# Score and softmax stage of the differential attention: row-tiled float32r score matmuls, fused mask and row extremum, one four-bank score tile, merged softmax scalars

A Trainium2 kernel in Tile, reviewed for correctness before it was run.

## The reference

~~~python
import math
import jax, jax.numpy as jnp
from jax import lax
import numpy as np
D_MODEL = 1024
BATCH = 1
SEQ = 1024
DEPTH = 2
N_MIXERS = 2
N_GLA = (DEPTH + 1) // 2
N_DIFF = DEPTH // 2
GLA_HEADS = 4
GLA_DK = D_MODEL // 2
GLA_DV = D_MODEL
GLA_HK = GLA_DK // GLA_HEADS
GLA_HV = GLA_DV // GLA_HEADS
GLA_GATE_RANK = 16
GLA_TAU = 16.0
GLA_CHUNK = 64
DIFF_HEADS = 8
DIFF_HEAD_DIM = D_MODEL // (2 * DIFF_HEADS)
Q_BLOCK = 128
D_FF = -(-8 * D_MODEL // (3 * 256)) * 256
NORM_EPS = 1e-6
SUBLN_EPS = 1e-5
kernel_name = "hybrid_gla_diffattn_swiglu"
def rmsnorm(x, g, eps=NORM_EPS):
    xf = x.astype(jnp.float32)
    y = xf * lax.rsqrt(jnp.mean(xf * xf, axis=-1, keepdims=True) + eps)
    return (y * g.astype(jnp.float32)).astype(x.dtype)
def gla_mixer(h, w_in, w_gate_a, w_gate_b, b_gate, g_norm, w_out):
    B, S, _ = h.shape
    H, HK, HV, C = GLA_HEADS, GLA_HK, GLA_HV, GLA_CHUNK
    N = S // C
    proj = h @ w_in
    q, k, v, r = jnp.split(proj, [GLA_DK, 2 * GLA_DK, 2 * GLA_DK + GLA_DV], axis=-1)
    gk = jax.nn.log_sigmoid(((h @ w_gate_a) @ w_gate_b + b_gate).astype(jnp.float32)) / GLA_TAU
    def to_chunks(t, d):
        return t.reshape(B, N, C, H, d).transpose(1, 0, 3, 2, 4).astype(jnp.float32)
    qc = to_chunks(q, HK) * (HK ** -0.5)
    kc = to_chunks(k, HK)
    vc = to_chunks(v, HV)
    gc = to_chunks(gk, HK)
    causal = jnp.tril(jnp.ones((C, C), dtype=bool))
    def step(state, inp):
        qi, ki, vi, gi = inp
        b = jnp.cumsum(gi, axis=-2)
        o_inter = jnp.einsum('bhck,bhkv->bhcv', qi * jnp.exp(b), state)
        rel = b[:, :, :, None, :] - b[:, :, None, :, :]
        rel = jnp.where(causal[:, :, None], rel, -jnp.inf)
        attn = jnp.einsum('bhik,bhjk,bhijk->bhij', qi, ki, jnp.exp(rel))
        o = o_inter + jnp.einsum('bhij,bhjv->bhiv', attn, vi)
        b_last = b[:, :, -1:, :]
        new_state = (jnp.exp(b_last[:, :, 0, :, None]) * state
                     + jnp.einsum('bhck,bhcv->bhkv', ki * jnp.exp(b_last - b), vi))
        return new_state, o
    state0 = jnp.zeros((B, H, HK, HV), jnp.float32)
    _, o = lax.scan(step, state0, (qc, kc, vc, gc))
    o = o.transpose(1, 0, 3, 2, 4).reshape(B, S, H, HV)
    o = rmsnorm(o, g_norm).astype(h.dtype)
    o = o.reshape(B, S, GLA_DV) * jax.nn.silu(r)
    return o @ w_out
def diff_mixer(h, w_in, lam_q1, lam_k1, lam_q2, lam_k2, g_norm, w_out, lambda_init):
    B, S, _ = h.shape
    H, d = DIFF_HEADS, DIFF_HEAD_DIM
    proj = h @ w_in
    q, k, v = jnp.split(proj, 3, axis=-1)
    q = q.reshape(B, S, H, 2, d).transpose(0, 2, 3, 1, 4)
    k = k.reshape(B, S, H, 2, d).transpose(0, 2, 3, 1, 4)
    v = v.reshape(B, S, H, 2 * d).transpose(0, 2, 1, 3)
    lam = (jnp.exp(jnp.sum(lam_q1.astype(jnp.float32) * lam_k1.astype(jnp.float32)))
           - jnp.exp(jnp.sum(lam_q2.astype(jnp.float32) * lam_k2.astype(jnp.float32)))
           + lambda_init)
    scale = d ** -0.5
    outs = []
    for blk in range(S // Q_BLOCK):
        q0, kend = blk * Q_BLOCK, (blk + 1) * Q_BLOCK
        qb = q[:, :, :, q0:kend]
        kb = k[:, :, :, :kend]
        vb = v[:, :, :kend]
        s = jnp.einsum('bhcqd,bhckd->bhcqk', qb, kb).astype(jnp.float32) * scale
        qpos = q0 + jnp.arange(Q_BLOCK)
        kpos = jnp.arange(kend)
        s = jnp.where(kpos[None, :] <= qpos[:, None], s, -jnp.inf)
        p = jax.nn.softmax(s, axis=-1)
        a = p[:, :, 0] - lam * p[:, :, 1]
        outs.append(jnp.einsum('bhqk,bhkv->bhqv', a.astype(vb.dtype), vb))
    o = jnp.concatenate(outs, axis=2)
    o = rmsnorm(o, g_norm, SUBLN_EPS) * (1.0 - lambda_init)
    o = o.astype(h.dtype).transpose(0, 2, 1, 3).reshape(B, S, H * 2 * d)
    return o @ w_out
def swiglu(h, w_in, w_out):
    gate, up = jnp.split(h @ w_in, 2, axis=-1)
    return (jax.nn.silu(gate) * up) @ w_out
def setup_inputs(seed: int = 0) -> dict:
    key = jax.random.key(seed)
    ks = jax.random.split(key, 20)
    D = D_MODEL
    def w(k, shape, fan_in):
        return jax.random.normal(k, shape, jnp.float32) * fan_in ** -0.5
    def gain(k, shape):
        return 1.0 + 0.02 * jax.random.normal(k, shape, jnp.float32)
    gla_in_w = 2 * GLA_DK + 2 * GLA_DV
    return {
        "x": jax.random.normal(ks[0], (BATCH, SEQ, D), jnp.float32),
        "gla_w_in": w(ks[1], (N_GLA, D, gla_in_w), D),
        "gla_w_gate_a": w(ks[2], (N_GLA, D, GLA_GATE_RANK), D),
        "gla_w_gate_b": w(ks[3], (N_GLA, GLA_GATE_RANK, GLA_DK), GLA_GATE_RANK),
        "gla_b_gate": 0.1 * jax.random.normal(ks[4], (N_GLA, GLA_DK), jnp.float32),
        "gla_norm": gain(ks[5], (N_GLA, GLA_HV)),
        "gla_w_out": w(ks[6], (N_GLA, GLA_DV, D), GLA_DV),
        "diff_w_in": w(ks[7], (N_DIFF, D, 3 * D), D),
        "diff_lam_q1": 0.1 * jax.random.normal(ks[8], (N_DIFF, DIFF_HEAD_DIM), jnp.float32),
        "diff_lam_k1": 0.1 * jax.random.normal(ks[9], (N_DIFF, DIFF_HEAD_DIM), jnp.float32),
        "diff_lam_q2": 0.1 * jax.random.normal(ks[10], (N_DIFF, DIFF_HEAD_DIM), jnp.float32),
        "diff_lam_k2": 0.1 * jax.random.normal(ks[11], (N_DIFF, DIFF_HEAD_DIM), jnp.float32),
        "diff_norm": gain(ks[12], (N_DIFF, 2 * DIFF_HEAD_DIM)),
        "diff_w_out": w(ks[13], (N_DIFF, D, D), D),
        "norm_mixer": gain(ks[14], (DEPTH, D)),
        "norm_ffn": gain(ks[15], (DEPTH, D)),
        "ffn_w_in": w(ks[16], (DEPTH, D, 2 * D_FF), D),
        "ffn_w_out": w(ks[17], (DEPTH, D_FF, D), D_FF),
        "norm_final": gain(ks[18], (D,)),
    }
def reference(x, gla_w_in, gla_w_gate_a, gla_w_gate_b, gla_b_gate, gla_norm, gla_w_out,
              diff_w_in, diff_lam_q1, diff_lam_k1, diff_lam_q2, diff_lam_k2, diff_norm,
              diff_w_out, norm_mixer, norm_ffn, ffn_w_in, ffn_w_out, norm_final):
    for i in range(DEPTH):
        h = rmsnorm(x, norm_mixer[i])
        j = i // N_MIXERS
        if i % N_MIXERS == 0:
            y = gla_mixer(h, gla_w_in[j], gla_w_gate_a[j], gla_w_gate_b[j], gla_b_gate[j],
                          gla_norm[j], gla_w_out[j])
        else:
            lambda_init = 0.8 - 0.6 * math.exp(-0.3 * i)
            y = diff_mixer(h, diff_w_in[j], diff_lam_q1[j], diff_lam_k1[j], diff_lam_q2[j],
                           diff_lam_k2[j], diff_norm[j], diff_w_out[j], lambda_init)
        x = x + y
        x = x + swiglu(rmsnorm(x, norm_ffn[i]), ffn_w_in[i], ffn_w_out[i])
    return rmsnorm(x, norm_final)
_drawn_inputs = setup_inputs
def setup_inputs(seed=0):
    import zlib
    import numpy as np
    out = dict(_drawn_inputs(seed))
    spreads = {}
    factors = {'gla_norm': 3.797,
     'diff_lam_k1': 8.0,
     'diff_lam_q2': 8.0,
     'diff_norm': 6.419,
     'norm_ffn': 2.761,
     'norm_final': 2.902}
    for name, (base, spread) in spreads.items():
        noise = np.random.default_rng([zlib.crc32(name.encode()), seed]).standard_normal(out[name].shape)
        drawn = base * np.exp(spread * noise) if base else spread * noise
        out[name] = __import__('jax').numpy.asarray(drawn.astype(out[name].dtype))
    for name, factor in factors.items():
        out[name] = (out[name] * factor).astype(out[name].dtype)
    return out
~~~

## The kernel before

This version passed the check below.

Parts that the change does not touch are left out, as marked.

~~~python
import math
from contextlib import ExitStack
import concourse.bass as bass
import concourse.tile as tile
from concourse import mybir
from concourse._compat import with_exitstack
F32 = mybir.dt.float32
F32R = mybir.dt.float32r
BF16 = mybir.dt.bfloat16
U8 = mybir.dt.uint8
AF = mybir.ActivationFunctionType
ALU = mybir.AluOpType
AX = mybir.AxisListType
P = 128
S = 1024
D = 1024
KD = D // P
NH = 2
HT = S // NH
GH = 4
CPH = HT // P
DH = 8
DFT = 22
NW = 5
CW = 2 * P
NG = 5
SCRATCH = 1024
LEVELS = (64, 32, 16, 8, 4, 2, 1)
LAMBDA_INIT = 0.8 - 0.6 * math.exp(-0.3 * 1)
def merge(main, filler):
# ... lines 31 to 33 left out
    n, k = len(main), len(filler)
    for i, f in enumerate(main):
        out.append(f)
        upto = (i + 1) * k // n
# ... lines 38 to 44 left out
def trunk_kernel(ctx: ExitStack, tc: tile.TileContext, xT, gin, gv, ga, gb, gout,
                 din, dv, dout, fin, foutc, foutd, vecs, lamv, outT):
    nc = tc.nc
    mm = nc.tensor.matmul
    const = ctx.enter_context(tc.tile_pool(name="const", bufs=1))
    xpool = ctx.enter_context(tc.tile_pool(name="xpool", bufs=1))
    hpool = ctx.enter_context(tc.tile_pool(name="hpool", bufs=1))
    tmp = ctx.enter_context(tc.tile_pool(name="tmp", bufs=2))
    ident = const.tile([P, P], F32, name="ident")
    ones = const.tile([P, P], F32, name="ones")
    onesr = const.tile([P, P], F32R, name="onesr")
    cmask = const.tile([P, P], F32, name="cmask")
    vec = const.tile([P, 48], F32, name="vec")
    neglam = const.tile([P, 1], F32, name="neglam")
    gdiff = const.tile([P, 1], F32, name="gdiff")
    eps6 = const.tile([P, 1], F32, name="eps6")
    eps5 = const.tile([P, 1], F32, name="eps5")
    xt = [[xpool.tile([P, HT], F32, name=f"x{k}_{s}") for s in range(NH)] for k in range(KD)]
    def load_x(s, ks=range(KD)):
        for k in ks:
            nc.sync.dma_start(out=xt[k][s], in_=xT[k * P:(k + 1) * P, s * HT:(s + 1) * HT])
    nc.scalar.dma_start(out=vec, in_=vecs)
    nc.vector.memset(ones, 1.0)
    nc.vector.tensor_copy(out=onesr, in_=ones)
    nc.vector.memset(eps6, 1e-6)
    nc.vector.memset(eps5, 1e-5)
    nc.gpsimd.affine_select(out=ident, in_=ones, pattern=[[-1, P]], base=0, channel_multiplier=1,
                            compare_op=ALU.is_equal, fill=0.0)
    nc.vector.memset(cmask, 0.0)
    nc.gpsimd.affine_select(out=cmask, in_=cmask, pattern=[[-1, P]], base=0, channel_multiplier=1,
                            compare_op=ALU.is_ge, fill=-1e30)
    dots = const.tile([P, 2], F32, name="dots")
    def lam_consts():
        lamb = tmp.tile([P, HT], F32, name="sq", bufs=2)[:, :256].rearrange("p (a b) -> p a b", a=4)
        nc.scalar.dma_start(out=lamb, in_=lamv.partition_broadcast(P))
        pr = tmp.tile([P, HT], F32, name="sq", bufs=2)[:, :128].rearrange("p (a b) -> p a b", a=2)
        for i in range(2):
            nc.vector.tensor_tensor(out=pr[:, i, :], in0=lamb[:, 2 * i, :], in1=lamb[:, 2 * i + 1, :], op=ALU.mult)
        nc.vector.reduce_sum(out=dots, in_=pr, axis=AX.X)
        nc.scalar.activation(out=dots, in_=dots, func=AF.Exp)
        nc.vector.tensor_tensor(out=neglam, in0=dots[:, 1:2], in1=dots[:, 0:1], op=ALU.subtract)
        nc.vector.tensor_scalar(out=neglam, in0=neglam, scalar1=-LAMBDA_INIT, scalar2=None, op0=ALU.add)
        nc.vector.tensor_scalar(out=gdiff, in0=vec[:, 42:43], scalar1=1.0 - LAMBDA_INIT, scalar2=None,
                                op0=ALU.mult)
    wpool = ctx.enter_context(tc.tile_pool(name="wpool", bufs=1))
    dram = ctx.enter_context(tc.tile_pool(name="dram", bufs=1, space=bass.MemoryType.DRAM))
    PS = {}
    def psum(pc, *pools):
        for name, bufs in pools:
            PS[name] = pc.enter_context(tc.tile_pool(name=name, bufs=bufs, space=bass.MemoryType.PSUM,
                                                     reuse_waits="tile"))
    def bank(name="A"):
        return PS[name].tile([P, HT], F32, name=f"ps{name}")
    turn = {"i": 3}
    def raw_w():
        return wpool.tile([P, 1024], F32, name="wraw", bufs=2)
    def w_set(i):
        return [wpool.tile([P, 1024], F32R, name=f"w{i}{c}") for c in "hl"]
    def load_w(src, sub=nc.vector.tensor_tensor):
        raw = raw_w()
        hi, lo = w_set(turn["i"])
        turn["i"] = (turn["i"] + 1) % NW
        nc.sync.dma_start(out=raw, in_=src)
        nc.scalar.copy(out=hi, in_=raw)
        tmp_last["w"] = sub(out=lo, in0=raw, in1=hi.bitcast(F32), op=ALU.subtract).ins
        return hi, lo
    def split(hi, lo, src):
        ins = nc.scalar.copy(out=hi, in_=src)
        nc.vector.tensor_tensor(out=lo, in0=src, in1=hi.bitcast(F32), op=ALU.subtract)
        return ins
    def mm3(ps, ahi, alo, bhi, blo, start, stop):
        mm(ps, ahi, bhi, start=start, stop=False)
        mm(ps, ahi, blo, start=False, stop=False)
        mm(ps, alo, bhi, start=False, stop=stop)
    tmp_last = {}
    def exp_ln_table():
        return tc.keep_in_program_order(nc.scalar.preload_act_table_set("natural_log_exp_and_others"))
    def scratch(name):
        return tmp.tile([P, HT], F32, name=name, bufs=2 if name == "sq" else 1)
    def rstd_of(sqsum, n, eps, pool, rs=None, t=None, c=slice(0, HT), parts=False):
        ps = bank(pool)[:, c]
        sqsum = sqsum[:, c]
        if parts:
            hi = tmp.tile([P, HT], F32R, name="sq", bufs=2)[:, c]
            lo = tmp.tile([P, HT], F32R, name="rs", bufs=1)[:, c]
            nc.scalar.copy(out=hi, in_=sqsum)
            nc.vector.tensor_tensor(out=lo, in0=sqsum, in1=hi.bitcast(F32), op=ALU.subtract)
            mm(ps, onesr, hi, start=True, stop=False)
            mm(ps, onesr, lo, start=False, stop=True)
        else:
            mm(ps, ones, sqsum, start=True, stop=True)
        rs = (rs or scratch("rs"))[:, c]
        rstd_chain(ps, rs, (t or scratch("sq"))[:, c], n, eps)
        return rs
    def rstd_chain(ps, rs, t, n, eps):
        nc.scalar.activation(out=rs, in_=ps, func=AF.Ln, scale=1.0 / n, bias=eps6 if eps == 1e-6 else eps5)
        tmp_last["rs"] = nc.scalar.activation(out=rs, in_=rs, func=AF.Exp, scale=-0.5).ins
        nc.vector.scalar_tensor_tensor(out=t, in0=ps, scalar=n * eps, in1=rs, op0=ALU.add, op1=ALU.mult)
        nc.vector.scalar_tensor_tensor(out=t, in0=t, scalar=-0.5 / n, in1=rs, op0=ALU.mult, op1=ALU.mult)
        nc.vector.scalar_tensor_tensor(out=rs, in0=t, scalar=1.5, in1=rs, op0=ALU.add, op1=ALU.mult)
    def squares(s, ks, acc=None, c=slice(0, HT)):
        for k in ks:
            sq = scratch("sq") if acc else scratch("sqacc")
            nc.scalar.activation(out=sq[:, c], in_=xt[k][s][:, c], func=AF.Square)
            if acc:
                tmp_last["sq"] = nc.vector.tensor_tensor(out=acc[:, c], in0=acc[:, c], in1=sq[:, c], op=ALU.add).ins
            acc = acc or sq
        return acc
    def rms_stats(s, rs=None, pool="A"):
        return rstd_of(squares(s, range(KD)), D, 1e-6, pool, rs)
    hh = [[None] * NH for _ in range(KD)]
    hl = [[None] * NH for _ in range(KD)]
    def norm_h(gcol, s, pool="A", rs=None, ks=range(KD)):
        rs = rs or rms_stats(s, pool=pool)
        for k in ks:
            t = tmp.tile([P, HT], F32, name="sq", bufs=2)
            nc.vector.scalar_tensor_tensor(out=t, in0=xt[k][s], scalar=vec[:, gcol + k:gcol + k + 1],
                                           in1=rs, op0=ALU.mult, op1=ALU.mult)
            hh[k][s] = hpool.tile([P, HT], F32R, name=f"hh{k}_{s}")
            hl[k][s] = hpool.tile([P, HT], F32R, name=f"hl{k}_{s}")
            split(hh[k][s], hl[k][s], t)
    def h_of(s):
        return [hh[k][s] for k in range(KD)], [hl[k][s] for k in range(KD)]
    def proj_half(w, s, ps, ks=range(KD)):
        hi, lo = w
        for k in ks:
            mm3(ps, hi[:, k * P:(k + 1) * P], lo[:, k * P:(k + 1) * P], hh[k][s], hl[k][s],
                k == 0, k == KD - 1)
    def out_half(wts, acts, s, m, ps=None):
        ps = bank() if ps is None else ps
        n = len(wts)
        for i, ((hi, lo), (ah, al)) in enumerate(zip(wts, acts)):
            mm3(ps, hi[:, m * P:(m + 1) * P], lo[:, m * P:(m + 1) * P], ah, al, i == 0, i == n - 1)
        nc.vector.tensor_tensor(out=xt[m][s], in0=xt[m][s], in1=ps, op=ALU.add)
    def first_weights(layer, s):
        w = []
        for i in range(2):
# ... lines 182 to 184 left out
            for j in range(2):
                hi, lo = [hpool.tile([P, HT], F32R, name=f"h{c}{2 * i + j}_{s}") for c in "hl"]
                split(hi, lo, raw[:, j * HT:(j + 1) * HT])
                blk += [(hi[:, o:o + P], lo[:, o:o + P]) for o in range(0, HT, P)]
            w.append(blk)
        return {"g": w[0], "u": w[1]}
    pcA = ExitStack()
    psum(pcA, ("A", 3), ("B", 5))
    with ExitStack() as pc:
        gp = pc.enter_context(tc.tile_pool(name="gp", bufs=1))
        spare = {"s": None, "i": 0}
        def work():
            if spare["s"] is None:
                return gp.tile([P, HT], F32, name="u", bufs=5)
            i = spare["i"] = (spare["i"] + 1) % 20
            if i >= 14:
                return gp.tile([P, HT], F32, name="u", bufs=5)
            return hpool.tile([P, HT], F32, name="u", tag=f"h{'hl'[i % 2]}{i // 2}_{spare['s']}")
        gbt = gp.tile([P, 512], F32R, name="gbt")
        attn = [gp.tile([P, HT], F32, name=f"attn{i}") for i in range(2)]
# ... lines 205 to 212 left out
        def gate1_steps(w, s, ps):
            def one(k):
                for h in (hh[k][s], hl[k][s]):
                    mm(ps, w[:, k * P:(k + 1) * P], h, start=k == 0 and h is hh[k][s],
                       stop=k == KD - 1 and h is hl[k][s])
            return [lambda k=k: one(k) for k in range(KD)]
        scale = {}
        def first_tokens(k):
            x, g = xt[k][0], vec[:, k:k + 1]
            hh[k][0], hl[k][0] = [hpool.tile([P, HT], F32R, name=f"h{c}{k}_0") for c in "hl"]
            nc.scalar.mul(hh[k][0], x, g)
            nc.vector.scalar_tensor_tensor(out=hl[k][0], in0=x, scalar=g, in1=hh[k][0].bitcast(F32), op0=ALU.mult,
                                           op1=ALU.subtract)
            scale["acc"] = squares(0, [k], scale.get("acc"))
        def first_scale():
            acc = scale["acc"]
            ps = bank("B")[:, :CPH]
            for t in range(CPH):
                mm(ps[:, t:t + 1], acc[:, t * P:(t + 1) * P], ones[:, :1], start=True, stop=True)
            scale["row"] = rstd_of(acc, D, 1e-6, "B", hpool.tile([P, HT], F32, name="hl7_1"))
            scale["col"], t = [gp.tile([P, CPH], F32, name=f"scale{i}") for i in range(2)]
            rstd_chain(ps, scale["col"], t, D, 1e-6)
        def scaled(out, ps, s, f=None):
            if s == 0:
                if f is None:
                    nc.vector.tensor_tensor(out=out, in0=ps, in1=scale["row"][:out.shape[0], :], op=ALU.mult)
                else:
                    nc.vector.scalar_tensor_tensor(out=out, in0=ps, scalar=f, in1=scale["row"], op0=ALU.mult,
                                                   op1=ALU.mult)
            elif f is None:
# ... lines 243 to 245 left out
        def load_gate2():
            raw = work()
            sgn = gp.tile([P, 1], F32, name="sgn")
# ... lines 249 to 258 left out
        def gate1_out(s, ps):
            g1[s] = gp.tile([P, HT], F32R, name="g1")
# ... lines 261 to 270 left out
        def build_masks():
            for a in attn:
                nc.gpsimd.memset(a, 0.0)
            for m in LEVELS[2:] + (0,):
# ... lines 275 to 277 left out
                mk = gp.tile([P, n], U8, name=f"mask{m}")
# ... lines 279 to 289 left out
        def qk_out(which, u, ps):
            t = gp.tile([P, HT], F32, name=which, bufs=2)
            scaled(t, ps, u // GH, 128 ** -0.5 if which == "q" else None)
            tl[which, u] = t
        def late_stats():
            scale["late"] = rms_stats(1, hpool.tile([P, HT], F32, name="hh7_1"))
# ... lines 296 to 301 left out
        def qkv_steps(u):
# ... lines 303 to 309 left out
            def vstep(t, c):
                if t == 0:
                    c["w"] = [load_w(gv[h, i]) for i in range(2)]
                if t % 2 == 0:
                    c["ps"] = bank()
                    tl["v", u, t // 2] = gp.tile([P, 2, 256], F32, name=f"v{t // 2}", bufs=2)
# ... lines 316 to 339 left out
        def r_steps(u):
            s, h = divmod(u, GH)
            def rstep(vt):
# ... lines 343 to 345 left out
                t = gp.tile([P, HT], F32, name=f"sr{vt}")
# ... lines 347 to 349 left out
        def unit_steps(u):
# ... lines 351 to 354 left out
            def gate():
# ... lines 356 to 361 left out
                b = tl["b", u] = gp.tile([P, HT], F32, name="b", bufs=2)
# ... lines 363 to 369 left out
            def level(m):
# ... lines 371 to 375 left out
                L = work()
# ... lines 377 to 405 left out
                else:
                    nc.vector.copy_predicated(out=av[:, :, 1, :], mask=w(masks[m]), data=w(ps[:, :256]))
            def diag():
                q, k = tl["q", u], tl["k", u]
                ps = bank("B")
# ... lines 411 to 428 left out
            def qdec():
                eb = work()
                nc.scalar.activation(out=eb, in_=tl["b", u], func=AF.Exp, scale=1.0 / 16.0)
                c["last"] = gp.tile([P, CPH], F32, name="last", bufs=2)
# ... lines 433 to 435 left out
            def state():
                kdT, last = c["kdT"], c["last"]
                for t in range(c["n"]):
# ... lines 439 to 443 left out
                    if t == CPH - 1:
                        st = gp.tile([P, 256], F32, name=f"sth{h}")
                    else:
                        st = gp.tile([P, 256], F32, name="st", bufs=3)
# ... lines 448 to 470 left out
            def norm2():
                acc = tmp.tile([P, HT], F32, name="sqacc", bufs=1)
                sq = tmp.tile([P, HT], F32, name="sq", bufs=2)
# ... lines 474 to 477 left out
                for vt in range(2):
# ... lines 479 to 482 left out
                    oh = gp.tile([P, HT], F32R, name=f"oh{vt}", bufs=2)
                    ol = gp.tile([P, HT], F32R, name=f"ol{vt}", bufs=2)
# ... lines 485 to 536 left out
        NU = NH * GH
# ... lines 538 to 564 left out
    def swiglu(layer, gcol, first_w, last, first=0):
        a, b = first, 1 - first
        KH = KD // 2
        JS = range(KH)
        ND = 2
        tt = nc.vector.tensor_tensor
        with ExitStack() as pc:
            fp = pc.enter_context(tc.tile_pool(name=f"fp{layer}", bufs=1, reuse_waits="tile"))
            acts, W, st, B, c = {}, {0: first_w}, {}, {}, {}
            def ftile(name, shape=HT, dt=F32, bufs=1):
                return fp.tile([P, shape], dt, name=name, bufs=bufs)
# ... lines 576 to 581 left out
            def silu_tile():
                return wpool.tile([P, 1024], F32, name="w3l")[:, :HT]
# ... lines 584 to 591 left out
            def prep_up(f):
# ... lines 593 to 596 left out
                u = wpool.tile([P, 1024], F32R, name="w3h")
# ... lines 598 to 615 left out
            def direct_out(f, s, pg, pu):
                sg = silu_tile()
                nc.scalar.activation(out=sg, in_=pg, func=AF.Silu)
                finish(f, s, sg, pu)
            def prod(ps, f, wn, bn, cont=False):
                for i, ((ah, al), (bh, bl)) in enumerate(zip(W[f][wn], B[bn])):
                    s = i == 0 and not cont
# ... lines 623 to 625 left out
            def p1(f):
# ... lines 627 to 629 left out
                d["p1"] = tmp.tile([P, HT], F32, name="rs", bufs=1)
# ... lines 631 to 701 left out
            stash = [dram.tile([P, 7168 if g < NG else 2048], F32, name=f"stash{layer}_{g}") for g in range(NG + 1)]
            NAMES = ("B11", "T1", "T2", "B22", "B21", "T3", "T4")
            X, SB, blk = {}, {}, {}
            def slots(g):
                ft = lambda ns: [[ftile(f"t{n}{x}{j}", dt=F32R) for x in "hl"] for n in ns for j in JS]
                ht = lambda ks, s: [[hpool.tile([P, HT], F32R, name=f"h{x}{k}_{s}") for x in "hl"] for k in ks]
                if g % 2 == 0:
                    w4 = [wpool.tile([P, 1024], F32R, name=f"w4{x}") for x in "hl"]
# ... lines 710 to 714 left out
            def stash_steps(g):
                def load(names):
                    X.setdefault(g, {})
                    for n in names:
                        X[g][n] = X["slots", g][n]
                        for j in range(2):
                            o = (2 * NAMES.index(n) + j) * HT
                            nc.sync.dma_start(out=X[g][n][j][1].bitcast(F32), in_=stash[g][:, o:o + HT])
                def sp(n, j):
                    def go():
                        hi, lo = X[g][n][j]
# ... lines 726 to 745 left out
            def chunk(g, i, loaded=None):
                raw, sm = loaded or chunk_load(g, i)
                w = SB[g, i] = {}
                def put(names, hi, lo, o, src):
                    n = len(names) * CW
                    ins = split(hi[:, o:o + n], lo[:, o:o + n], src)
# ... lines 752 to 759 left out
                else:
# ... lines 761 to 764 left out
                    put(("S4", "S1"), *[hpool.tile([P, HT], F32R, name=f"h{x}{i}_{b}") for x in "hl"], 0,
                        sm[:, 2 * CW:])
            PR = {1: ("A11", "B11", "u", ((0, a),)), 6: ("S2", "T2", "u", ((0, b),)), 7: ("S3", "T3", "u", ((4, b),)),
                  4: ("A22", "T4", "u", ((4, a),)), 5: ("S1", "T1", "v", ((4, b),)), 3: ("S4", "B22", "v", ((0, b),)),
                  2: ("A12", "B21", "w", ((0, a),))}
            PB = {}
            def oprod(g, i, n, c=slice(0, HT)):
                wn, xn, bk, tg = PR[n]
                cont = n not in (1, 5)
# ... lines 774 to 788 left out
            def direct_weights(half):
                w = [[], []]
                for f in range(2):
                    raw = raw_w()
                    nc.sync.dma_start(out=raw, in_=foutd[layer, f])
                    for mh in range(2):
# ... lines 795 to 797 left out
                        else:
                            t = [hpool.tile([P, HT], F32R, name=f"h{x}{KH + k}_{b}") for x in "hl"]
# ... lines 800 to 802 left out
            def direct_acts(s):
                for j in range(2):
                    if s == a:
                        hi, lo = [hpool.tile([P, HT], F32R, name=f"h{x}{j}_{a}") for x in "hl"]
# ... lines 807 to 809 left out
                    nc.sync.dma_start(out=raw, in_=stash[NG][:, (s == b) * 1024 + j * HT:(s == b) * 1024 + (j + 1) * HT])
                    split(hi, lo, raw)
                    acts[4 * NG + j, s] = hi, lo
            WB = {}
            def direct_outp(w, s, ms):
                for m in ms:
                    ps = bank("B" if s == a and m == 3 or s == a and m > 3 else "A")
                    o = m % 4 * P
                    for j, (hi, lo) in enumerate(w[m // 4]):
                        mm3(ps, hi[:, o:o + P], lo[:, o:o + P], *acts[4 * NG + j, s], j == 0, j == 1)
                    if s == a and m < 4:
                        WB[m] = ps
                    else:
                        tt(out=xt[m][s], in0=xt[m][s], in1=ps, op=ALU.add)
            def t_tiles(n, j):
                if n == 1:
                    return [hpool.tile([P, HT], F32R, name=f"h{x}{j}_{b}") for x in "hl"]
                return [ftile(f"t{n}{x}{j}", dt=F32R) for x in "hl"]
            def whole(t, k):
                tt(out=t, in0=hh[k][a].bitcast(F32), in1=hl[k][a].bitcast(F32), op=ALU.add)
                return t
            def normed(k, t):
                nc.vector.scalar_tensor_tensor(out=t, in0=xt[k][b], scalar=vec[:, gcol + k:gcol + k + 1],
                                               in1=c["rs"], op0=ALU.mult, op1=ALU.mult)
                return t
            def w_temp(i):
                return [wpool.tile([P, 1024], F32, name=f"w{i}{x}") for x in "hl"]
            def norm_b():
                h = {}
                c["t2"] = [t[:, o:o + HT] for t in w_temp(2) for o in (0, HT)]
                for j in JS:
                    h[KH + j] = [hpool.tile([P, HT], F32R, name=f"h{x}{KH + j}_{b}") for x in "hl"]
                    split(*h[KH + j], normed(KH + j, c["t2"][j]))
                c["t3"] = [t[:, o:o + HT] for t in w_temp(4) for o in (0, HT)]
                for j in JS:
                    h[j] = ftile(f"t3h{j}", dt=F32R), ftile(f"t4l{j}", dt=F32R)
                    split(*h[j], normed(j, c["t3"][j]))
                B["B22"] = [h[KH + j] for j in JS]
                return h
            def combos():
                t1 = c["t1"] = [whole(ftile(f"t4h{j}"), j) for j in JS]
                t2, t3 = c["t2"], c["t3"]
                for j in JS:
                    tt(out=t1[j], in0=t3[j], in1=t1[j], op=ALU.subtract)
                    tt(out=t3[j], in0=t2[j], in1=t3[j], op=ALU.subtract)
                    tt(out=t2[j], in0=t2[j], in1=t1[j], op=ALU.subtract)
            def combos4():
                t2 = c["t2"]
                t4 = c["t4"] = [whole(ftile(f"t3l{j}"), KH + j) for j in JS]
                for j in JS:
                    tt(out=t4[j], in0=t4[j], in1=t2[j], op=ALU.subtract)
            def t_split(n):
                B[f"T{n}"] = [t_tiles(n, j) for j in JS]
                for j in JS:
                    split(*B[f"T{n}"][j], c[f"t{n}"][j])
            prep_direct(1)
            h = [(hh[k][a], hl[k][a]) for k in range(KD)]
# ... lines 867 to 870 left out
            h = norm_b()
            with tc.issue_after(tmp_last["rs"]):
                for f in range(ND):
                    direct_out(f, a, *ps[f])
# ... lines 875 to 879 left out
            t_split(2)
            p1(ND)
            p6(ND)
            t_split(1)
            p2(ND)
            with tc.issue_after(tmp_last["p1"]):
                combos4()
                t_split(4)
            p5(ND)
            with tc.issue_after(tmp_last["p1"]):
                t_split(3)
            p4(ND)
            p7(ND)
            p3(ND)
            for f in list(range(ND + 1, DFT - 3)) + [DFT - 2, DFT - 1, DFT - 3]:
                prep_gate(f)
                prep_up(f)
                p1(f)
                p4(f)
                if f == DFT - 3:
# ... lines 900 to 911 left out
            direct_outp(wd, a, range(4))
            with tc.issue_after(tmp_last["p5"]):
                emit(split0[2:4])
                chunk(0, 0, c0)
# ... lines 916 to 926 left out
            for t, g, i, n in order:
                if n == 1:
                    M = 4 * g + i + 1
# ... lines 930 to 944 left out
            wd = direct_weights(b)
            with tc.issue_after(tmp_last["silu"]):
                pre = exp_ln_table()
            with tc.issue_after(pre.ins):
                last(lambda: direct_outp(wd, b, range(KD)),
                     lambda n, *c: [oprod(NG - 1, i, n, *c) for i in range(4)])
    def to_attention(direct, blocks):
        for n in (5, 3):
            blocks(n)
        norm_h(8, 0)
        direct()
    swiglu(0, 16, first0, to_attention)
    pcA.close()
    with ExitStack() as pc:
        turn["i"] = 3
        ap = pc.enter_context(tc.tile_pool(name="ap", bufs=1, reuse_waits="tile"))
        psum(pc, ("S", 2), ("O", 1), ("C", 1), ("A", 2))
        ql = [[ap.tile([P, HT], F32R, name=f"ql{i}_{m}") for m in range(2)] for i in range(2)]
        for i in range(2):
            for m in range(2):
                nc.gpsimd.memset(ql[i][m][64:128, :].bitcast(F32), 0.0)
        tl = {}
        scale = 64 ** -0.5
        def dproj_steps(n):
            cq, ck, cv = {}, {}, {}
            def qstep(s):
                if "w" not in cq:
                    cq["w"] = load_w(din[n])
                ps = bank()
                proj_half(cq["w"], s, ps)
                for m in range(2):
                    src = ps[64 * m:64 * m + 64, :]
                    hi = ap.tile([P, HT], F32R, name=f"qh{m}", bufs=2)
                    nc.scalar.mul(hi[0:64, :], src, scale)
                    nc.scalar.mul(hi[64:128, :], src, scale)
                    nc.vector.scalar_tensor_tensor(out=ql[s][m][0:64, :], in0=src, scalar=scale,
                                                   in1=hi[0:64, :].bitcast(F32), op0=ALU.mult, op1=ALU.subtract)
                    tl["q", n, s, m] = (hi, ql[s][m])
            def kstep(s):
                if "w" not in ck:
                    ck["w"] = load_w(din[DH + n])
                ps = bank()
                proj_half(ck["w"], s, ps)
                for m in range(2):
                    src = ps[64 * m:64 * m + 64, :]
                    kk = ap.tile([P, HT], F32R, name=f"kk{m}", bufs=3)
                    nc.scalar.copy(out=kk[0:64, :], in_=src)
                    nc.vector.tensor_tensor(out=kk[64:128, :], in0=src, in1=kk[0:64, :].bitcast(F32),
                                            op=ALU.subtract)
                    tl["k", n, s, m] = kk
            def vstep(t):
                if t == 0:
                    cv["w"] = [load_w(dv[n // 2, i]) for i in range(2)]
                    tl["v", n // 2] = ap.tile([P, 8, 256], F32, name="vd", bufs=1)
                if t % 2 == 0:
                    cv["ps"] = bank()
                ps = cv["ps"][:, (t % 2) * 256:(t % 2 + 1) * 256]
                s, o = t // CPH, (t % CPH) * P
                for k in range(KD):
# ... lines 1004 to 1007 left out
                if t % 2 == 1:
                    nc.scalar.copy(out=tl["v", n // 2][:, t - 1:t + 1, :].rearrange("p a b -> p (a b)"),
                                   in_=cv["ps"])
            Q = [lambda s=s: qstep(s) for s in range(NH)]
            K = [lambda s=s: kstep(s) for s in range(NH)]
            V = [lambda t=t: vstep(t) for t in range(8)] if n % 2 == 0 else []
            return Q, K, V
        def att_steps(n, s):
            v = n % 2
            c = {}
            def scores(i):
                W = (i + 1) * P
                o = (i % CPH) * P
                sums = []
                for m in range(2):
                    qh, qlo = tl["q", n, s, m]
                    sp = PS["S"].tile([P, S], F32, name="sp")
                    for b in range((W + HT - 1) // HT):
                        w = min(HT, W - b * HT)
                        kk = tl["k", n, b, m]
                        out = sp[:, b * HT:b * HT + w]
                        mm(out, qh[:, o:o + P], kk[:, :w], start=True, stop=False)
                        mm(out, qlo[:, o:o + P], kk[:, :w], start=False, stop=True)
                    diag = sp[:, W - P:W]
                    nc.vector.tensor_tensor(out=diag, in0=diag, in1=cmask, op=ALU.add)
                    mx = ap.tile([P, 1], F32, name="mx", bufs=4)
                    nc.vector.reduce_max(out=mx, in_=sp[:, :W], axis=AX.X, negate=True)
                    p = ap.tile([P, S], F32, name=f"p{m}", bufs=2 - m)
                    sm = ap.tile([P, 1], F32, name="sm", bufs=6)
                    nc.scalar.activation(out=p[:, :W], in_=sp[:, :W], func=AF.Exp, bias=mx,
                                         accum_out=sm)
                    nc.vector.reciprocal(out=sm, in_=sm)
                    if m == 1:
                        nc.vector.tensor_tensor(out=sm, in0=sm, in1=neglam, op=ALU.mult)
                    c["p", i, m] = p
                    sums.append(sm)
                p0, p1 = c["p", i, 0], c["p", i, 1]
                nc.vector.tensor_scalar(out=p0[:, :W], in0=p0[:, :W], scalar1=sums[0], scalar2=None, op0=ALU.mult)
                nc.vector.scalar_tensor_tensor(out=p0[:, :W], in0=p1[:, :W], scalar=sums[1], in1=p0[:, :W],
                                               op0=ALU.mult, op1=ALU.add)
            def values(i):
                o = (i % CPH) * P
                p0 = c["p", i, 0]
                aT = ap.tile([P, S], F32, name="aT", bufs=1)
                for b0 in range(0, i + 1, 4):
                    nb = min(4, i + 1 - b0)
                    tp = bank("C")
                    for j in range(nb):
                        nc.tensor.transpose(tp[:, j * P:(j + 1) * P], p0[:, (b0 + j) * P:(b0 + j + 1) * P], ident)
                    nc.scalar.copy(out=aT[:, b0 * P:(b0 + nb) * P], in_=tp[:, :nb * P])
                if o == 0:
                    c["op"] = bank("O")
                for j in range(i + 1):
                    mm(c["op"][:, o:o + P], tl["v", n // 2][:, j, v * P:(v + 1) * P], aT[:, j * P:(j + 1) * P],
                       start=j == 0, stop=j == i)
            def dnorm():
                if (n, s) == (DH - 1, 0):
                    o, sq, rs, t = [hpool.tile([P, HT], F32, name=f"h{x}_0") for x in ("h4", "l4", "h5", "l5")]
                else:
                    o, rs, t = scratch("sqacc"), None, None
                    sq = scratch("sq")
                nc.scalar.copy(out=o, in_=c["op"])
                nc.scalar.activation(out=sq, in_=o, func=AF.Square)
                rs = rstd_of(sq, 128, 1e-5, "C", rs, t, parts=n < DH - 1)
                nc.vector.scalar_tensor_tensor(out=o, in0=o, scalar=gdiff, in1=rs, op0=ALU.mult, op1=ALU.mult)
                if n == DH - 1:
                    oh, ol = [hpool.tile([P, HT], F32R, name=f"h{x}{7 - s}_0") for x in "hl"]
                else:
                    i = 2 * s + 1 if n == DH - 2 else 2 * (n % 2) + s
                    oh, ol = [ap.tile([P, HT], F32R, name=f"do{x}{i}") for x in "hl"]
                split(oh, ol, o)
                tl["on", n, s] = (oh, ol)
            i0 = s * CPH
            return ([lambda i=i: scores(i) for i in range(i0, i0 + CPH)],
                    [lambda i=i: values(i) for i in range(i0, i0 + CPH)], dnorm)
        def dout_steps(ns, s, wout):
            def one(m):
                for n in ns:
                    if n not in wout:
                        wout[n] = load_w(dout[n * P:(n + 1) * P, :])
                ps = None
                if len(ns) > 2 and m in (2, 3, 4, 5):
                    if m % 2 == 0:
                        wout["ps"] = PS["S"].tile([P, S], F32, name="sp")
                    ps = wout["ps"][:, m % 2 * HT:(m % 2 + 1) * HT]
                out_half([wout[n] for n in ns], [tl["on", n, s] for n in ns], s, m, ps)
            return [lambda m=m: one(m) for m in range(KD)]
        proj = [dproj_steps(n) for n in range(DH)]
        Qs, Ks, Vs = [[pr[i] for pr in proj] for i in range(3)]
        blocks = []
        w = [{} for _ in range(DH)]
        for n in range(0, DH, 2):
            last = n == DH - 2
            if n > 0:
# ... lines 1102 to 1119 left out
        emit([Qs[0][0], Ks[0][0]])
        with tc.issue_after(tmp_last["w"]):
            norm_h(8, 1, "C")
        emit(Vs[0][:4])
        steps = [att_steps(*blk[0]) for blk in blocks]
        steps[0][0][0]()
        for i, (blk, fill, tail, after) in enumerate(blocks):
            sc, va, dn = steps[i]
            main = [sc[1], va[0], sc[2], va[1], sc[3], va[2]]
            if blk == (DH - 2, 1):
                emit(merge(main, fill) + [Ks[DH - 1][1], Qs[DH - 1][1]])
            else:
                emit(merge(main, fill))
            if i + 1 < len(blocks):
                steps[i + 1][0][0]()
# ... lines 1135 to 1138 left out
    def out_tiles():
        for i in range(2 * NW):
            yield wpool.tile([P, 1024], F32, name=f"w{i // 2}{'hl'[i % 2]}")
        for i in range(4, 2 * KD):
            yield hpool.tile([P, HT], F32, name=f"h{'hl'[i % 2]}{i // 2}_1")
    outs = out_tiles()
    def final(s, rs, c, pool):
        w = c.stop - c.start
        for k in range(KD):
# ... lines 1148 to 1151 left out
            if k in pool:
                nc.scalar.mul(x, x, g)
                nc.gpsimd.tensor_tensor(out=y, in0=x, in1=rs, op=ALU.mult)
            else:
                nc.vector.scalar_tensor_tensor(out=y, in0=x, scalar=g, in1=rs, op0=ALU.mult, op1=ALU.mult)
            if i + w == HT:
                k0 = k + 1 - HT // w
                nc.sync.dma_start(out=outT[k0 * P:(k + 1) * P, s * HT + c.start:s * HT + c.stop]
                                  .rearrange("(k p) c -> p k c", p=P), in_=o.rearrange("p (k c) -> p k c", c=w))
    def finish(direct, blocks):
        cols = slice(0, HT // 2), slice(HT // 2, HT)
        spare = [[hpool.tile([P, HT], F32, name=f"h{x}{k}_1") for x in "hl"] for k in range(2)]
        rs = rms_stats(1)
        direct()
        final(1, rs, slice(0, HT), range(KD))
        blocks(5)
        acc = squares(0, range(KD // 2, KD))
# ... lines 1169 to 1175 left out
        final(0, rs[1], cols[1], (1, 5))
    psum(ctx, ("B", 5), ("A", 3))
    swiglu(1, 24, first1, finish, first=1)
def _layout(i):
# ... lines 1180 to 1190 left out
    out["xT"] = f(a["x"][0].T)
    out["gin"] = mtiles(np.concatenate([gw[:, :1024], gw[:, 2048:]], axis=1))
    out["gv"] = vtiles(gw[:, 1024:2048])
    out["ga"] = mtiles(np.pad(np.tile(a["gla_w_gate_a"][0], (1, 2)), ((0, 0), (0, 96))))[0]
# ... lines 1195 to 1210 left out
    vecs = np.zeros((P, 48), np.float32)
    for j, v in enumerate((a["norm_mixer"][0], a["norm_mixer"][1], a["norm_ffn"][0], a["norm_ffn"][1],
                           a["norm_final"])):
        vecs[:, 8 * j:8 * j + 8] = col(v)
# ... lines 1215 to 1219 left out
_ORDER = ["xT", "gin", "gv", "ga", "gb", "gout", "din", "dv", "dout", "fin", "foutc", "foutd", "vecs", "lamv"]
def kernel(**inputs):
# ... lines 1222 to 1225 left out
    from concourse.bass_utils import run_bass_kernel_spmd as _run
    nc = _bacc.Bacc("TRN2", target_bir_lowering=False, num_devices=1, dynamic_dma_scratch_size=SCRATCH)
    lay = _layout(inputs)
    arrays, args = {}, []
    for name in _ORDER:
        a = lay[name]
        arrays[f"in_{name}"] = a
        args.append(nc.dram_tensor(f"in_{name}", a.shape, _mybir.dt.from_np(a.dtype), kind="ExternalInput").ap())
    args.append(nc.dram_tensor("out_0", (D, S), _mybir.dt.float32, kind="ExternalOutput").ap())
    with _tile.TileContext(nc) as tc:
        trunk_kernel(tc, *args)
    r = _run(nc, [arrays], core_ids=[0])
    return np.ascontiguousarray(r.results[0]["out_0"].T)[None]
~~~

## The change

The score stage stops duplicating q and stacking k. Each head keeps plain hi and lo tiles of q and k, and the two 64-row halves of the array compute the two score maps side by side with three K=64 products each. Scores are produced negated, so a single vector pass adds the causal mask and takes the row minimum, and that minimum is directly the bias of an Exp with scale -1. The two row sums share one [P, 2] tile, which makes the reciprocal and the multiplication by (1, -lambda) one instruction each. The score pool becomes one four-bank tile, and the final output projection borrows all four banks of it.

~~~diff
--- before.py
+++ after.py
@@ -52,11 +52,10 @@
     tmp = ctx.enter_context(tc.tile_pool(name="tmp", bufs=2))
     ident = const.tile([P, P], F32, name="ident")
     ones = const.tile([P, P], F32, name="ones")
     onesr = const.tile([P, P], F32R, name="onesr")
-    cmask = const.tile([P, P], F32, name="cmask")
+    lam = const.tile([P, 2], F32, name="lam")
     vec = const.tile([P, 48], F32, name="vec")
-    neglam = const.tile([P, 1], F32, name="neglam")
     gdiff = const.tile([P, 1], F32, name="gdiff")
     eps6 = const.tile([P, 1], F32, name="eps6")
     eps5 = const.tile([P, 1], F32, name="eps5")
     xt = [[xpool.tile([P, HT], F32, name=f"x{k}_{s}") for s in range(NH)] for k in range(KD)]
@@ -69,11 +68,8 @@
     nc.vector.memset(eps6, 1e-6)
     nc.vector.memset(eps5, 1e-5)
     nc.gpsimd.affine_select(out=ident, in_=ones, pattern=[[-1, P]], base=0, channel_multiplier=1,
                             compare_op=ALU.is_equal, fill=0.0)
-    nc.vector.memset(cmask, 0.0)
-    nc.gpsimd.affine_select(out=cmask, in_=cmask, pattern=[[-1, P]], base=0, channel_multiplier=1,
-                            compare_op=ALU.is_ge, fill=-1e30)
     dots = const.tile([P, 2], F32, name="dots")
     def lam_consts():
         lamb = tmp.tile([P, HT], F32, name="sq", bufs=2)[:, :256].rearrange("p (a b) -> p a b", a=4)
         nc.scalar.dma_start(out=lamb, in_=lamv.partition_broadcast(P))
@@ -81,8 +77,10 @@
         for i in range(2):
             nc.vector.tensor_tensor(out=pr[:, i, :], in0=lamb[:, 2 * i, :], in1=lamb[:, 2 * i + 1, :], op=ALU.mult)
         nc.vector.reduce_sum(out=dots, in_=pr, axis=AX.X)
         nc.scalar.activation(out=dots, in_=dots, func=AF.Exp)
+        neglam = lam[:, 1:2]
+        nc.vector.memset(lam, 1.0)
         nc.vector.tensor_tensor(out=neglam, in0=dots[:, 1:2], in1=dots[:, 0:1], op=ALU.subtract)
         nc.vector.tensor_scalar(out=neglam, in0=neglam, scalar1=-LAMBDA_INIT, scalar2=None, op0=ALU.add)
         nc.vector.tensor_scalar(out=gdiff, in0=vec[:, 42:43], scalar1=1.0 - LAMBDA_INIT, scalar2=None,
                                 op0=ALU.mult)
@@ -957,42 +955,35 @@
     pcA.close()
     with ExitStack() as pc:
         turn["i"] = 3
         ap = pc.enter_context(tc.tile_pool(name="ap", bufs=1, reuse_waits="tile"))
-        psum(pc, ("S", 2), ("O", 1), ("C", 1), ("A", 2))
-        ql = [[ap.tile([P, HT], F32R, name=f"ql{i}_{m}") for m in range(2)] for i in range(2)]
-        for i in range(2):
-            for m in range(2):
-                nc.gpsimd.memset(ql[i][m][64:128, :].bitcast(F32), 0.0)
+        psum(pc, ("S", 1), ("O", 1), ("C", 1), ("A", 2))
         tl = {}
-        scale = 64 ** -0.5
+        scale = -64 ** -0.5
+        cmask = ap.tile([P, S], F32, name="cmask")
+        nc.gpsimd.memset(cmask, 0.0)
+        nc.gpsimd.affine_select(out=cmask[:, S - P:], in_=cmask[:, S - P:], pattern=[[-1, P]], base=0,
+                                channel_multiplier=1, compare_op=ALU.is_ge, fill=1e30)
         def dproj_steps(n):
             cq, ck, cv = {}, {}, {}
             def qstep(s):
                 if "w" not in cq:
                     cq["w"] = load_w(din[n])
                 ps = bank()
                 proj_half(cq["w"], s, ps)
-                for m in range(2):
-                    src = ps[64 * m:64 * m + 64, :]
-                    hi = ap.tile([P, HT], F32R, name=f"qh{m}", bufs=2)
-                    nc.scalar.mul(hi[0:64, :], src, scale)
-                    nc.scalar.mul(hi[64:128, :], src, scale)
-                    nc.vector.scalar_tensor_tensor(out=ql[s][m][0:64, :], in0=src, scalar=scale,
-                                                   in1=hi[0:64, :].bitcast(F32), op0=ALU.mult, op1=ALU.subtract)
-                    tl["q", n, s, m] = (hi, ql[s][m])
+                hi, lo = [ap.tile([P, HT], F32R, name=f"q{x}", bufs=2) for x in "hl"]
+                nc.scalar.mul(hi, ps, scale)
+                nc.vector.scalar_tensor_tensor(out=lo, in0=ps, scalar=scale, in1=hi.bitcast(F32), op0=ALU.mult,
+                                               op1=ALU.subtract)
+                tl["q", n, s] = (hi, lo)
             def kstep(s):
                 if "w" not in ck:
                     ck["w"] = load_w(din[DH + n])
                 ps = bank()
                 proj_half(ck["w"], s, ps)
-                for m in range(2):
-                    src = ps[64 * m:64 * m + 64, :]
-                    kk = ap.tile([P, HT], F32R, name=f"kk{m}", bufs=3)
-                    nc.scalar.copy(out=kk[0:64, :], in_=src)
-                    nc.vector.tensor_tensor(out=kk[64:128, :], in0=src, in1=kk[0:64, :].bitcast(F32),
-                                            op=ALU.subtract)
-                    tl["k", n, s, m] = kk
+                hi, lo = [ap.tile([P, HT], F32R, name=f"k{x}", bufs=3) for x in "hl"]
+                split(hi, lo, ps)
+                tl["k", n, s] = (hi, lo)
             def vstep(t):
                 if t == 0:
                     cv["w"] = [load_w(dv[n // 2, i]) for i in range(2)]
                     tl["v", n // 2] = ap.tile([P, 8, 256], F32, name="vd", bufs=1)
@@ -1017,34 +1008,37 @@
             c = {}
             def scores(i):
                 W = (i + 1) * P
                 o = (i % CPH) * P
-                sums = []
-                for m in range(2):
-                    qh, qlo = tl["q", n, s, m]
-                    sp = PS["S"].tile([P, S], F32, name="sp")
+                sm = ap.tile([P, 2], F32, name="sm", bufs=3)
+                qh, qlo = tl["q", n, s]
+                both = PS["S"].tile([P, 2 * S], F32, name="sp")
+                sps = both[:, :S], both[:, S:]
+                rows = slice(0, 64), slice(64, 128)
+                with tc.high_priority(200):
                     for b in range((W + HT - 1) // HT):
                         w = min(HT, W - b * HT)
-                        kk = tl["k", n, b, m]
-                        out = sp[:, b * HT:b * HT + w]
-                        mm(out, qh[:, o:o + P], kk[:, :w], start=True, stop=False)
-                        mm(out, qlo[:, o:o + P], kk[:, :w], start=False, stop=True)
-                    diag = sp[:, W - P:W]
-                    nc.vector.tensor_tensor(out=diag, in0=diag, in1=cmask, op=ALU.add)
+                        kh, klo = tl["k", n, b]
+                        for x, (q, k) in enumerate(((qh, kh), (qh, klo), (qlo, kh))):
+                            for m in range(2):
+                                ins = mm(sps[m][:, b * HT:b * HT + w], q[rows[m], o:o + P], k[rows[m], :w],
+                                         start=x == 0, stop=x == 2)
+                                if (b, x, m) != (0, 0, 0):
+                                    tc.keep_in_program_order(ins)
+                for m in range(2):
+                    sp = sps[m]
                     mx = ap.tile([P, 1], F32, name="mx", bufs=4)
-                    nc.vector.reduce_max(out=mx, in_=sp[:, :W], axis=AX.X, negate=True)
-                    p = ap.tile([P, S], F32, name=f"p{m}", bufs=2 - m)
-                    sm = ap.tile([P, 1], F32, name="sm", bufs=6)
-                    nc.scalar.activation(out=p[:, :W], in_=sp[:, :W], func=AF.Exp, bias=mx,
-                                         accum_out=sm)
-                    nc.vector.reciprocal(out=sm, in_=sm)
-                    if m == 1:
-                        nc.vector.tensor_tensor(out=sm, in0=sm, in1=neglam, op=ALU.mult)
+                    nc.vector.tensor_tensor_reduce(out=sp[:, :W], in0=sp[:, :W], in1=cmask[:, S - W:], scale=1.0,
+                                                   scalar=1e30, op0=ALU.add, op1=ALU.min, accum_out=mx)
+                    p = ap.tile([P, S], F32, name=f"p{m}", bufs=2)
+                    nc.scalar.activation(out=p[:, :W], in_=sp[:, :W], func=AF.Exp, scale=-1.0, bias=mx,
+                                         accum_out=sm[:, m:m + 1])
                     c["p", i, m] = p
-                    sums.append(sm)
+                nc.vector.reciprocal(out=sm, in_=sm)
+                nc.vector.tensor_tensor(out=sm, in0=lam, in1=sm, op=ALU.mult)
                 p0, p1 = c["p", i, 0], c["p", i, 1]
-                nc.vector.tensor_scalar(out=p0[:, :W], in0=p0[:, :W], scalar1=sums[0], scalar2=None, op0=ALU.mult)
-                nc.vector.scalar_tensor_tensor(out=p0[:, :W], in0=p1[:, :W], scalar=sums[1], in1=p0[:, :W],
+                nc.vector.tensor_scalar(out=p0[:, :W], in0=p0[:, :W], scalar1=sm[:, 0:1], scalar2=None, op0=ALU.mult)
+                nc.vector.scalar_tensor_tensor(out=p0[:, :W], in0=p1[:, :W], scalar=sm[:, 1:2], in1=p0[:, :W],
                                                op0=ALU.mult, op1=ALU.add)
             def values(i):
                 o = (i % CPH) * P
                 p0 = c["p", i, 0]
@@ -1086,11 +1080,11 @@
                     if n not in wout:
                         wout[n] = load_w(dout[n * P:(n + 1) * P, :])
                 ps = None
                 if len(ns) > 2 and m in (2, 3, 4, 5):
-                    if m % 2 == 0:
-                        wout["ps"] = PS["S"].tile([P, S], F32, name="sp")
-                    ps = wout["ps"][:, m % 2 * HT:(m % 2 + 1) * HT]
+                    if m == 2:
+                        wout["ps"] = PS["S"].tile([P, 2 * S], F32, name="sp")
+                    ps = wout["ps"][:, (m - 2) * HT:(m - 1) * HT]
                 out_half([wout[n] for n in ns], [tl["on", n, s] for n in ns], s, m, ps)
             return [lambda m=m: one(m) for m in range(KD)]
         proj = [dproj_steps(n) for n in range(DH)]
         Qs, Ks, Vs = [[pr[i] for pr in proj] for i in range(3)]
~~~

## The check

The check is the build for the chip, then a run in the instruction-level simulator with its race detector on. The run must end, and the outputs must be finite and agree with the reference within bounds. The ways it can end:

A. it passes
B. a data race: two accesses to the same memory (SBUF, PSUM or DRAM) that nothing orders, a PSUM bank conflict among them
C. a semaphore race: a wait that different increments can meet, or an increment or clear that is not ordered with a wait and can change what the wait sees
D. deadlock or hang: instructions wait on each other for ever, whether the build finds the cycle, the simulator stops, or the run times out
E. NaN or inf turns up in an output or on the way
F. wrong values: finite, but they differ from the reference by more than the check allows
G. a read of memory that was never written or still holds another tile's data, or an access out of bounds
H. the build refuses the kernel: no space, an operand or instruction that the hardware rules do not allow, or a check of the builder such as low-precision accumulation
I. the chip stops the program with an error

## The review, before the run

**Score PSUM tile.**
- `psum(pc, ("S", 1), ("O", 1), ("C", 1), ("A", 2))` with `[P, 2 * S]` fp32 takes 4+1+1+2 = 8 banks. The old layout took 2·2+1+1+2 = 8.
- Half m=0 writes banks 0 and 1 of the tile, and m=1 writes banks 2 and 3.
- The Trainium skill's PSUM page says two row tiles must not write one bank and quadrant together. Rows 0–63 only reach `sps[0]` and rows 64–127 only reach `sps[1]`, so concurrent pairs never share a bank.
- Each bank holds one group: `start=x == 0`, `stop=x == 2`. No second start clears an open group.
- DVE or ACT on one half while PE finishes the other half touches different banks.

**Slot cycles on S.**
- With one buffer, score i+1 waits for both Exps of score i. Those need `mx`, `sm` and a `p` slot.
- The `p` slot (2 buffers each) needs, for p0, an earlier `values`, which uses only C, O and `aT`. Nothing in that chain needs S.
- `dout_steps` now holds S from m=2 to m=5. Only the four-head call does this. Its half-0 operands include head 7, and `first=1` together with `[Ks[DH - 1][1], Qs[DH - 1][1]]` after block (6,1) suggests (7,0) is the last block. The borrow then follows every score.
- If scores were interleaved there, the later dout matmuls are unflagged and could still move ahead.

**Ordering marks.** Every score matmul except `(0, 0, 0)` gets `tc.keep_in_program_order(ins)`. Read as an edge to the preceding PE instruction, this is a chain inside one group, and the group floats with `high_priority(200)`. If it instead pinned a matmul behind all earlier PE work, a fill step blocked on a slot could close a cycle. Exempting the first matmul fits the chain reading. This place deserves the least trust.

**q and k buffers.** `qh`, `ql` have 2 buffers and `kh`, `kl` have 3, the same rotation as the old `qh{m}` and `kk{m}`. k(7,1) evicts k(6,0) and is emitted after the last score of (6,1), so the eviction agrees with program order.

**SBUF.**
- Old `ap` share: ql 8 + qh 8 + kk 12 + p 12 = 40 KiB.
- New share: q 8 + k 12 + p 16 + cmask 4 = 40 KiB.
- The const pool loses the 512-byte mask. It fits.

**Matmul legality.** Operands start at partition 0 or 64, with K=64 and M=128, and the output starts at partition 0. Only rows are tiled, so the forced full column group of float32r does no harm. Both operands are written as F32R by ACT or DVE.

**Values.**
- `scale = -64 ** -0.5` parses as -0.125, which is exact. The products qh·kh + qh·klo + qlo·kh are the same three terms as before.
- `affine_select` fills 1e30 where p − j < 0 in the last 128 columns. `cmask[:, S - W:]` is W wide and ends on that block, with zeros before it.
- min(−s + mask) = −max(s), and Exp of −(−s) − max(s) is the old softmax numerator. Masked entries give exp(−1e30) = 0.
- The fused instruction has one PSUM input and one SBUF input. Its start value of 1e30 is neutral for min.
- `lam` is set to 1.0, then column 1 becomes exp(d2) − exp(d1) − LAMBDA_INIT. `sm` becomes (1/s0, −lambda/s1), used as `sm[:, 0:1]` and `sm[:, 1:2]`.

**Uninitialised reads.** The b loop writes [0, W) of both halves, and nothing wider is read. The zero-filled `ql` rows are gone together with their reader. `cmask` is fully memset before its slice is changed.

**Names.** No visible use of the old `neglam`, `ql` or `tl["q", n, s, m]` remains. m=2 precedes 3, 4 and 5 in the step list, so `wout["ps"]` exists.

Residual doubt lies in the builder's view of `tensor_tensor_reduce` with min, in 64-row float32r matmuls, and in the ordering marks.

Chances: A 75%, B 4%, C 1%, D 7%, E 1%, F 4%, G 1%, H 6%, I 1%.
Forecast: A.

## The result

The version passed the check. It also gave the right result on a Trainium2 chip.

## Why

The simulator run and the chip run decide the outcome. The points below are read from the code, and every slip named is not run.

**Two row tiles, separate banks.** For each `b` and `x`, the two matmuls use `rows = slice(0, 64), slice(64, 128)` and write `sps[m]`. With `sps = both[:, :S], both[:, S:]`, map 0 owns the first two banks of the tile and map 1 the last two. At the same `b` the two writes are 1024 fp32 columns apart, so they never share a bank.

Packing both maps of a narrow row block into one bank would break this. The Trainium skill's "PSUM — Partial Sum Buffer" says that two row tiles writing one bank and quadrant collide. It also says that a second group's start clears the first group's written bits. Map 0's second product would then overwrite its first.

**Accumulation.** Each bank that a score step writes gets one group of three products, `start=x == 0`, `stop=x == 2`. These are qh·kh, qh·klo and qlo·kh. The old form got the same three terms from duplicated q rows, stacked k rows and a zero-padded lo tile. Dropping either term with a lo factor would lose part of the correction that the hi/lo split exists to keep.

**Sign chain.** `scale = -64 ** -0.5` is -0.125, so PSUM holds -s. The mask is `fill=1e30`, the reduction is `op1=ALU.min`, and the activation has `scale=-1.0, bias=mx`. The exponent is therefore s - max(s), and a masked entry gives zero.

The four signs must change together:
- With the old `fill=-1e30`, the minimum in every row with a masked column would be -1e30. The weight would go to the future columns, and the values would be finite and wrong.
- With `scale=-1.0` left out, masked entries would be exp(1e30), which is inf.

**Mask alignment.** `cmask[:, S - W:]` is W wide and ends in the triangular block, so that block falls on columns W-128 to W. Taking `cmask[:, :W]` would mask nothing for W below 1024.

**One score slot.** In code order, a score step takes the S tile, and its two Exp instructions are the last readers of it. The next score step comes later and waits for those readers. An Exp may itself wait for a `p` slot.

`main = [sc[1], va[0], sc[2], va[1], sc[3], va[2]]` follows an already issued `sc[0]`. With `bufs=2`, `sc[2]` needs the p0 slot that `va[0]` reads, and `va[0]` stands before it. `values` uses the C and O banks and never S, so this wait does not itself need the S slot. A `values` step that borrowed S could have closed a cycle.

**Space.** PSUM is 4+1+1+2 = 8 banks. Leaving `("S", 2)` with the wider tile would ask for 12. The visible `ap` tiles that changed, the small `sm` tiles aside, total 40 KiB per partition both before and after.

**Softmax scalars.** `nc.vector.memset(lam, 1.0)` comes before the two writes to `neglam`, which is column 1 of `lam`. `sm` then becomes (1/sum0, -lambda/sum1). A memset placed after those writes would have set -lambda to 1.

**Output projection.** The borrowed tile is sliced `(m - 2) * HT:(m - 1) * HT`. For m from 2 to 5 this covers columns 0 to 2048, one bank each, within bounds.

**Not settled.** The evidence does not show what `keep_in_program_order` and `high_priority(200)` do inside the scheduler, nor whether the result needs them. It does not show whether the paired matmuls overlap in time. The order of attention blocks and the four-head projection call lie in lines left out.

## On a chip

Nothing shown here says whether the simulator's check would see two row tiles in flight together disturb each other in PSUM; the Trainium skill's "PSUM — Partial Sum Buffer" describes such writes to one bank and quadrant as an error, or silently wrong sums when very narrow. The code keeps the two maps in different banks, and the chip run reported here gave the right result.

## The review in hindsight

The forecast of A was right. Two steps carried it. One was the bank count: "Rows 0–63 only reach `sps[0]` and rows 64–127 only reach `sps[1]`, so concurrent pairs never share a bank." The other was following the sign from `scale` through mask, minimum and Exp: "min(−s + mask) = −max(s)". Together they dealt with one possible conflict and one possible source of wrong values.

One step stood on less than it claimed. "Its half-0 operands include head 7" is not shown by any printed line, and the position of (7,0) as last block is an inference from nearby code. The review marked the second as a suggestion but stated the first as fact.

That the place it trusted least, `tc.keep_in_program_order(ins)`, closed no cycle was shown by the build and run and not by its argument. It offered a reading of the call that fits, and said so.

## What to carry to other kernels

When a change splits the contraction across row tiles of the array, work out which PSUM bank each tile writes at every step and check that no two concurrent tiles share one. When scores are negated to fuse a mask with a reduction, follow the sign through scale, fill, reduction and activation as one chain. When a pool drops to one larger slot, recount the banks and list what its last readers wait for, then check that each of those stands earlier in code and does not need the same slot.
